# A change to a kernel

A Trainium2 kernel in raw Bass for eight cores. Each change is traced through the code before it is run; then its result is given, and at the end why.

## The inputs

From the reference program:

~~~python
D_MODEL = 1024
BATCH = 8
SEQ = 2048
DEPTH = 4
DEC_BATCH = 128
DEC_SEQ = 4
PAST_LEN = 16384
PAGE_SIZE = 128
EPS = 1e-6
N_A = (DEPTH + 1) // 2
N_B = DEPTH // 2
CHUNK = 128
D_V = 2 * D_MODEL
H_A = 8
HD_A = D_V // H_A
POOL_WINDOWS = (2, 4, 8, 16)
N_POOL_GROUPS = len(POOL_WINDOWS)
GD_B = D_MODEL // N_POOL_GROUPS
POOL_BUF = max(POOL_WINDOWS) - 1
D_FF = 2816
CONV_W = 3
kernel_name = "hybrid_gmlp_pool_convffn_step"
def setup_inputs(seed: int = 0) -> dict:
    key = jax.random.key(seed)
    ks = jax.random.split(key, 20)
    f32 = jnp.float32
    nrm = lambda k, shape, s: jax.random.normal(k, shape, f32) * s
    return {
        "x_prompt": nrm(ks[0], (BATCH, SEQ, D_MODEL), 1.0),
        "x_sample": nrm(ks[1], (DEC_BATCH, DEC_SEQ, D_MODEL), 1.0),
        "state_pool": nrm(ks[2], (N_B, DEC_BATCH, POOL_BUF, D_MODEL), 1.0),
        "state_ffn_conv": nrm(ks[3], (DEPTH, DEC_BATCH, CONV_W - 1, D_FF), 0.5),
        "norm_mix": 1.0 + nrm(ks[4], (DEPTH, D_MODEL), 0.05),
        "norm_ffn": 1.0 + nrm(ks[5], (DEPTH, D_MODEL), 0.05),
        "norm_final": 1.0 + nrm(ks[6], (D_MODEL,), 0.05),
        "w_in_a": nrm(ks[7], (N_A, D_MODEL, 2 * D_V), D_MODEL ** -0.5),
        "g_v_a": 1.0 + nrm(ks[8], (N_A, D_V), 0.05),
        "w_s_a": nrm(ks[9], (N_A, H_A, CHUNK, CHUNK), CHUNK ** -0.5),
        "b_s_a": 1.0 + nrm(ks[10], (N_A, H_A, CHUNK), 0.05),
        "w_out_a": nrm(ks[11], (N_A, D_V, D_MODEL), D_V ** -0.5),
        "w_pool_b": nrm(ks[12], (N_B, N_POOL_GROUPS, GD_B, GD_B), GD_B ** -0.5),
        "scale_b": 1.0 + nrm(ks[13], (N_B, D_MODEL), 0.1),
        "w_gate": nrm(ks[14], (DEPTH, D_MODEL, D_FF), D_MODEL ** -0.5),
        "w_val": nrm(ks[15], (DEPTH, D_MODEL, D_FF), D_MODEL ** -0.5),
        "conv_w": nrm(ks[16], (DEPTH, CONV_W, D_FF), CONV_W ** -0.5),
        "conv_b": nrm(ks[17], (DEPTH, D_FF), 0.01),
        "w_down": nrm(ks[18], (DEPTH, D_FF, D_MODEL), D_FF ** -0.5),
    }
~~~

## The kernel

This version passes the check below. Parts that the changes do not touch are left out, as marked.

~~~python
import numpy as np
from contextlib import ExitStack
import concourse.bass as bass
import concourse.mybir as mybir
from concourse.bass_utils import run_bass_kernel_spmd
F32 = mybir.dt.float32
BF16 = mybir.dt.bfloat16
I32 = mybir.dt.int32
AF = mybir.ActivationFunctionType
ALU = mybir.AluOpType
N_CORES = 8
D = 1024
DFF = 2816
DV = 2048
DEPTH = 4
SEQ = 2048
NSEQ = 16
NG = 2
NP = 1024
NS = 32
NT = NP + NS
TB = [0, 384, 768, 1056]
TW = [384, 384, 288]
TT = 384
KC = 8
FC = 22
# ... lines 27 to 35 left out
        self.reads = []
# ... lines 37 to 51 left out
class Eng:
# ... lines 53 to 68 left out
    def op(self, fn, reads=(), writes=(), dsem=None):
        best = {}
        def add(t, raw):
            k = t.sem.name
            if k not in best:
                best[k] = [t, raw]
            else:
                if best[k][0].val < t.val:
                    best[k][0] = t
                best[k][1] = best[k][1] or raw
        for r in reads:
            for o in r.overl:
                if o.last_write is not None:
                    add(o.last_write, True)
                if r.space == "ps":
                    for t in o.reads:
                        add(t, False)
        for w in writes:
            for o in w.overl:
                if o.last_write is not None:
                    add(o.last_write, False)
                for t in o.reads:
                    add(t, False)
# ... lines 92 to 95 left out
        ins = fn(self.h)
        self.nops += 1
        if dsem is not None:
            dsem.count += 16
            ins.then_inc(dsem.sem, 16)
            tick = Tick(dsem.sem, dsem.count, dict(self.know))
        else:
            self.count += 1
            ins.then_inc(self.sem, 1)
# ... lines 105 to 118 left out
def tiles_of(c0, c1):
    return [t for t in range(3) if TB[t] < c1 and c0 < TB[t + 1]]
def build_program():
# ... lines 122 to 156 left out
    with es:
# ... lines 158 to 167 left out
        def alloc(name, shape, dt, off=None, pieces=None):
            b = Buf()
            nb = int(np.prod(shape[1:])) * esz(dt)
            if off is None:
                off = cursor[0]
                cursor[0] = al(off + nb)
            assert off + nb <= base + ARENA_BYTES, (name, off + nb - base, ARENA_BYTES)
            b.t = nc.alloc_sbuf_tensor_at(name, list(shape), dt, offset=off)
            b.off, b.nb, b.end = off, nb, al(off + nb)
            b.r = {}
            if pieces is None:
                b.r[None] = Res(reg, "sb", off, off + nb, name)
            else:
                for key, lo, hi in pieces:
                    b.r[key] = Res(reg, "sb", off + lo * esz(dt), off + hi * esz(dt), f"{name}{key}")
            b.all = list(b.r.values())
            return b
        def virt(name, i):
            return Res(reg, "v_" + name, i, i + 1, f"{name}{i}")
        def grid(nrow):
            return [((k, tt), k * NT + TB[tt], k * NT + TB[tt + 1]) for k in range(nrow) for tt in range(3)]
        def slots(n, w):
            return [((i,), i * w, (i + 1) * w) for i in range(n)]
        xT = alloc("xT", [128, KC, NT], F32, pieces=grid(KC))
        ring = alloc("ring", [128, RING // 2], BF16, pieces=[])
# ... lines 193 to 195 left out
        onesb = alloc("onesb", [128, 128], BF16)
        epsb = alloc("epsb", [128, 1], F32)
        pvd = alloc("pvd", [128, KC, 12], F32)
        pvf = alloc("pvf", [128, FC, 16], F32, pieces=[((i,), i * 128, min((i + 1) * 128, FC * 16)) for i in range(3)])
        msmf = alloc("msmf", [32, 8, 32], F32)
        msmf.all = [virt("msmf", i) for i in range(8)]
        msmp = alloc("msmp", [32, 8, 32], BF16)
        brow = alloc("brow", [1, 2, 8, 32], BF16)
        brow.all = [virt("brow", i) for i in range(16)]
        browM = alloc("browM", [128, 2, 512], BF16)
        browM.all = [virt("browM", i) for i in range(16)]
        band = alloc("band", [128, 4, BANDW], BF16)
        zl = alloc("zl", [128, 2, D], BF16, pieces=slots(2, D))
        convhist = alloc("convhist", [128, DEPTH, FC, 2], F32,
                         pieces=[((l, f), (l * FC + f) * 2, (l * FC + f + 1) * 2) for l in range(DEPTH) for f in range(FC)])
        rstd = alloc("rstd", [128, NT], F32, pieces=[((tt,), TB[tt], TB[tt + 1]) for tt in range(3)])
        gfin = alloc("gfin", [128, D], F32, off=rstd.off)
        stg = alloc("stg", [128, 2, D], F32, pieces=slots(2, D))
        vstat = alloc("vstat", [128, 4, 4], F32, pieces=slots(4, 4))
        nwt = alloc("nwt", [128, 2], F32)
        ASb = alloc("ASb", [128, FC, 8, 6], F32, pieces=[((f,), f * 48, (f + 1) * 48) for f in range(FC)])
        cin = alloc("cin", [128, 3, 128], F32, pieces=slots(3, 128))
        cout = alloc("cout", [128, 3, 128], F32, pieces=slots(3, 128))
        junk = alloc("junk", [128, 1024], BF16)
        nws = alloc("nws", [128, 3, 4], F32, pieces=slots(3, 4))
        hst = alloc("hst", [128, 3, 4], F32, pieces=slots(3, 4))
        PH = cursor[0]
        hB = alloc("hB", [128, KC, NT], BF16, off=PH, pieces=grid(KC))
        UB = alloc("UB", [128, EC, NT], BF16, off=hB.end, pieces=grid(EC))
        gvb = alloc("gvb", [128, DV], F32, off=UB.end)
        wsf = alloc("wsf", [128, 8, 128], F32, off=gvb.end)
        wsp = alloc("wsp", [128, 2, 8 * 128], BF16, off=wsf.end, pieces=slots(2, 1024))
        vsb = alloc("vsb", [128, DV], F32, off=wsp.end, pieces=slots(2, 1024))
        vb = alloc("vb", [128, 2, DV], BF16, off=vsb.end, pieces=[((i, h), i * DV + h * 1024, i * DV + (h + 1) * 1024) for i in range(2) for h in range(2)])
        mT = alloc("mT", [128, FC, NT], BF16, off=hB.end, pieces=grid(FC))
        cb = alloc("cb", [128, 4, 384], F32, off=mT.end, pieces=slots(4, 384))
        cst = alloc("cst", [128, FC * 16], F32, off=mT.end)
        sqb = alloc("sqb", [128, 2, KC, 384], BF16, off=cb.end, pieces=[((i, k), (i * KC + k) * 384, (i * KC + k + 1) * 384) for i in range(2) for k in range(KC)])
        h47 = alloc("h47", [128, KC, 47], F32, off=sqb.end)
        pmB = alloc("pmB", [128, KC, NS], BF16, off=h47.end)
        sqx = alloc("sqx", [128, 2, 288], BF16, off=pmB.end, pieces=slots(2, 288))
        def sq_of(tt, kc):
            if tt == 2 and kc < 2:
                return sqx.t[:, kc, :], sqx.r[(kc,)]
            return sqb.t[:, tt % 2, kc, 0:TW[tt]], sqb.r[(tt % 2, kc)]
        xs = alloc("xs", [128, 3, D], F32, off=mT.end, pieces=slots(3, D))
        xq = alloc("xq", [128, 3, D], F32, off=UB.end, pieces=slots(3, D))
        ht = alloc("ht", [128, 3, D], BF16, off=xs.end, pieces=slots(3, D))
        gmix = alloc("gmix", [128, D], F32, off=ht.end)
        assert max(sqx.end, vb.end, gmix.end) <= base + ARENA_BYTES
        psum = es.enter_context(nc.psum_tensor("psum", [128, 4096], F32))
        bank_r = [Res(reg, "ps", b * 2048, (b + 1) * 2048, f"bank{b}") for b in range(8)]
        def bank(b, c0=0, c1=512):
            return psum[:, b * 512 + c0: b * 512 + c1]
        def mksem(n):
            return es.enter_context(nc.semaphore(n))
        es.enter_context(nc.Block())
        PE = Eng("pe", nc.tensor, mksem("s_pe"), self_safe=True)
        ACT = Eng("act", nc.scalar, mksem("s_act"))
        DVE = Eng("dve", nc.vector, mksem("s_dve"))
        POOL = Eng("pool", nc.gpsimd, mksem("s_pool"))
        SP = Eng("sp", nc.sync, mksem("s_sp"))
        dsems = []
        def newdsem(n):
            d = DmaSem(mksem(n))
            dsems.append(d)
            return d
        NRS = 10
        ring_sem = [newdsem(f"d_ring{i}") for i in range(NRS)]
        ring_v = [virt("ringsem", i) for i in range(NRS)]
        stg_ld = [newdsem(f"d_stgl{i}") for i in range(2)]
        stg_st = [newdsem(f"d_stgs{i}") for i in range(2)]
        xs_ld = [newdsem(f"d_xs{i}") for i in range(3)]
# ... lines 269 to 298 left out
        def pe(cost, fn, reads, writes):
            PE.op(fn, reads=reads, writes=writes)
            vt[0] += cost
# ... lines 302 to 316 left out
        def hold():
            b = nb()
            held.add(b)
# ... lines 320 to 325 left out
        for g in range(NG):
            for l in range(DEPTH):
                j = l // 2
                if l % 2 == 0:
                    for u in range(4):
                        plan(("U", g, l, u), w_in_a[j], u * 512, 512, KC)
                    for u in range(4):
                        plan(("V", g, l, u), w_in_a[j], DV + u * 512, 512, KC)
                    for q in range(4):
                        plan(("O", g, l, q), w_out_a[j], q * 256, 256, EC)
                else:
                    plan(("P", g, l), w_pool_b[j], 0, 256, KC)
                for u in range(6):
                    cw = min(512, DFF - u * 512)
                    plan(("G", g, l, u), w_gate[l], u * 512, cw, KC)
                    plan(("A", g, l, u), w_val[l], u * 512, cw, KC)
                for dc in range(KC):
                    plan(("D", g, l, dc), w_down[l], dc * 128, 128, FC)
# ... lines 344 to 375 left out
        POOL.op(lambda e: e.memset(onesb.t[:], 1.0), writes=onesb.all)
# ... lines 377 to 382 left out
        def xs_of(g, c):
            return (xq, c - 3, xq_ld) if g == 0 and 3 <= c < 6 else (xs, c % 3, xs_ld)
        def load_x(g, c, held_for=()):
            n = 128 if c < 8 else NS
            src = x_prompt[g * NP + c * 128:g * NP + (c + 1) * 128, :] if c < 8 else x_sample[g * NS:(g + 1) * NS, :]
# ... lines 388 to 404 left out
        def tr_pvd(e):
            for kc in range(KC):
                i = e.transpose(bank(7, kc * 16, kc * 16 + 11), vecs[0:11, kc * 128:(kc + 1) * 128], ident.t[0:11, 0:11])
            return i
        def pvd_part():
            PE.op(tr_pvd, reads=vec_r + stg_guard + ident.all, writes=[bank_r[7]])
            DVE.op(lambda e: e.tensor_copy(out=pvd.t[:, :, 0:11], in_=bank(7, 0, 128).rearrange("p (k c) -> p k c", c=16)[:, :, 0:11]),
                   reads=[bank_r[7]], writes=pvd.all)
        DVE.op(lambda e: e.tensor_copy(out=identB.t[:], in_=ident.t[:]), reads=ident.all, writes=identB.all)
        def rsqrt(n, k):
            vr = [vstat.r[(k,)]]
            x, y, t = vstat.t[0:n, k, 2:3], vstat.t[0:n, k, 3:4], nwt.t[0:n, 0:1]
            DVE.op(lambda e: e.tensor_scalar(out=y.bitcast(I32), in0=x.bitcast(I32), scalar1=-0.5, scalar2=float(0x5F3759DF), op0=ALU.mult, op1=ALU.add), reads=vr, writes=vr)
            for it, c in enumerate((-3.0, -12.0, -768.0)):
                DVE.op(lambda e: e.scalar_tensor_tensor(out=t, in0=y, scalar=x, in1=y, op0=ALU.mult, op1=ALU.mult), reads=vr, writes=nwt.all)
                DVE.op(lambda e: e.scalar_tensor_tensor(out=y, in0=t, scalar=c, in1=y, op0=ALU.add, op1=ALU.mult), reads=vr + nwt.all, writes=vr)
            DVE.op(lambda e: e.tensor_scalar(out=y, in0=y, scalar1=-1.0 / 8192, scalar2=None, op0=ALU.mult), reads=vr, writes=vr)
            return y, vr
        sflip = [0]
        def row_stats(n, src, srcr, width):
# ... lines 425 to 428 left out
            DVE.op(lambda e: e.tensor_scalar(out=vstat.t[0:n, k, 2:3], in0=vstat.t[0:n, k, 0:1], scalar1=EPS, scalar2=None, op0=ALU.add),
                   reads=[vstat.r[(k,)]], writes=[vstat.r[(k,)]])
            return rsqrt(n, k)
        def span(c):
            return c * 128, (128 if c < 8 else NS)
        def x_src(g, c):
            return x_prompt[g * NP + c * 128:g * NP + (c + 1) * 128, :] if c < 8 else x_sample[g * NS:(g + 1) * NS, :]
        def newton(bf, w):
            x, t, y = (bf.t[:, i, 0:w] for i in range(3))
            xr, tr, yr = ([bf.r[(i,)]] for i in range(3))
            DVE.op(lambda e: e.tensor_scalar(out=y.bitcast(I32), in0=x.bitcast(I32), scalar1=-0.5, scalar2=float(0x5F3759DF), op0=ALU.mult, op1=ALU.add), reads=xr, writes=yr)
            for c in (-3.0, -12.0, -768.0):
                DVE.op(lambda e: e.tensor_tensor(out=t, in0=y, in1=y, op=ALU.mult), reads=yr, writes=tr)
                DVE.op(lambda e: e.tensor_tensor(out=t, in0=t, in1=x, op=ALU.mult), reads=tr + xr, writes=tr)
                DVE.op(lambda e: e.scalar_tensor_tensor(out=y, in0=t, scalar=c, in1=y, op0=ALU.add, op1=ALU.mult), reads=tr + yr, writes=yr)
            DVE.op(lambda e: e.tensor_scalar(out=y, in0=y, scalar1=-1.0 / 8192, scalar2=None, op0=ALU.mult), reads=yr, writes=yr)
        def h_stat(g, tt):
# ... lines 446 to 451 left out
            DVE.op(lambda e: e.tensor_scalar(out=hst.t[:, 0, 0:3], in0=hst.t[:, 0, 0:3], scalar1=EPS, scalar2=None, op0=ALU.add), reads=[hst.r[(0,)]], writes=[hst.r[(0,)]])
            newton(hst, 3)
            for i, c in enumerate(cs):
                n = span(c)[1]
                bf, k, _ = xs_of(g, c)
                DVE.op(lambda e: e.scalar_tensor_tensor(out=ht.t[0:n, i, :], in0=bf.t[0:n, k, :], scalar=hst.t[0:n, 2, i:i + 1], in1=gmix.t[0:n, :], op0=ALU.mult, op1=ALU.mult),
                       reads=[bf.r[(k,)], hst.r[(2,)]] + gmix.all, writes=[ht.r[(i,)]])
        def h_mm(g, c):
# ... lines 460 to 463 left out
            def f(e):
                for kc in range(KC):
# ... lines 466 to 469 left out
            ACT.op(lambda e: e.activation(out=hB.t[:, :, col0:col0 + n], in_=pv[:, :, 0:n], func=AF.Copy),
                   reads=[bank_r[b], bank_r[b + 1]], writes=[hB.r[(kc, tt)] for kc in range(KC)])
# ... lines 472 to 474 left out
        def x_path(g, c):
# ... lines 476 to 479 left out
            def f(e):
                for kc in range(KC):
                    i = e.transpose(pv[:, kc, 0:n], stg.t[0:n, k, kc * 128:(kc + 1) * 128], ident.t[0:n, 0:n])
                return i
            pe(1.7, f, [stg.r[(k,)]] + ident.all, [bank_r[b], bank_r[b + 1]])
            tt = tiles_of(col0, col0 + n)[0]
            ACT.op(lambda e: e.activation(out=xT.t[:, :, col0:col0 + n], in_=pv[:, :, 0:n], func=AF.Copy),
                   reads=[bank_r[b], bank_r[b + 1]], writes=[xT.r[(kc, tt)] for kc in range(KC)])
        def y_path(g, c, given=None):
            col0, n = span(c)
            tt = tiles_of(col0, col0 + n)[0]
            b = npair()
            pv = psum[0:n, b * 512:b * 512 + 1024]
            def f(e):
                for kc in range(KC):
                    i = e.transpose(pv[:, kc * 128:(kc + 1) * 128], xT.t[:, kc, col0:col0 + n], ident.t[:])
                return i
            pe(1.7, f, [xT.r[(kc, tt)] for kc in range(KC)] + ident.all, [bank_r[b], bank_r[b + 1]])
            rs, rr = given or row_stats(n, pv, [bank_r[b], bank_r[b + 1]], D)
            bf, si, sem = (xs, c % 3, y_st) if given else (stg, c % 2, stg_st)
            DVE.op(lambda e: e.scalar_tensor_tensor(out=bf.t[0:n, si, :], in0=pv, scalar=rs, in1=gfin.t[0:n, :], op0=ALU.mult, op1=ALU.mult),
                   reads=[bank_r[b], bank_r[b + 1]] + rr + gfin.all, writes=[bf.r[(si,)]])
            dst = y_prompt[g * NP + col0:g * NP + col0 + 128, :] if c < 8 else y_sample[g * NS:(g + 1) * NS, :]
            SP.op(lambda e: e.dma_start(out=dst, in_=bf.t[0:n, si, :]), reads=[bf.r[(si,)]], dsem=sem[si])
        def token_stats(tt, toks, groups, sqv):
# ... lines 505 to 514 stand in the diff
            newton(nws, groups[-1][2])
# ... lines 516 to 527 stand in the diff
                   reads=[bank_r[b]] + epsb.all, writes=[rstd.r[(tt,)]])
            ACT.op(lambda e: e.activation(out=rstd.t[:, cs], in_=rstd.t[:, cs], func=AF.Exp, scale=-0.5), reads=[rstd.r[(tt,)]], writes=[rstd.r[(tt,)]])
        def norm_hB(tt, gidx, k0):
            cs = slice(TB[tt], TB[tt + 1])
            for kc in range(k0, k0 + 4):
                DVE.op(lambda e: e.scalar_tensor_tensor(out=hB.t[:, kc, cs], in0=xT.t[:, kc, cs], scalar=pvd.t[:, kc, gidx:gidx + 1],
                                                        in1=rstd.t[:, cs], op0=ALU.mult, op1=ALU.mult),
                       reads=[xT.r[(kc, tt)], rstd.r[(tt,)]] + pvd.all, writes=[hB.r[(kc, tt)]])
        def pool_tile(g, l, tt, done):
            j = l // 2
            sq0 = g * 8
            wp = ensure(("P", g, l))
            wpv = wp["view"]
            chunks = [c for c in range(9) if tiles_of(*((lambda a: (a[0], a[0] + a[1]))(span(c))))[0] == tt]
            def zv(c, ec, n=128):
                if c == 8:
                    return mT.t[0:NS, 18 + ec // 2, 768 + (ec % 2) * 128:768 + (ec % 2 + 1) * 128]
                return mT.t[0:n, 10 + ec, c * 128:(c + 1) * 128]
            def zr(c, ec):
                return mT.r[(18 + ec // 2, 2)] if c == 8 else mT.r[(10 + ec, c // 3)]
            def z_half(c, h):
                col0, n = span(c)
                b = nb()
                def f(e):
                    for q in range(2):
                        for cc in range(2):
                            kc = 4 * h + 2 * q + cc
                            i = e.matmul(bank(b, q * 256, (q + 1) * 256)[0:n, :], lhsT=hB.t[:, kc, col0:col0 + n], rhs=wpv[:, kc, :],
                                         start=(cc == 0), stop=(cc == 1))
                    return i
                pe(0.45, f, wp["res"] + [hB.r[(4 * h + q, tt)] for q in range(4)], [bank_r[b]])
                if c == 8:
                    out = mT.t[0:NS, 18 + 2 * h:20 + 2 * h, 768:1024]
                    inn = bank(b)[0:NS, :].rearrange("p (a b) -> p a b", b=256)
                else:
                    out = mT.t[:, 10 + 4 * h:14 + 4 * h, col0:col0 + 128]
                    inn = bank(b).rearrange("p (a b) -> p a b", b=128)
                ACT.op(lambda e: e.activation(out=out, in_=inn, func=AF.Copy, scale=nws.t[0:n, 2, c - 3 * tt:c - 3 * tt + 1]),
                       reads=[bank_r[b], nws.r[(2,)]], writes=[zr(c, 4 * h + q) for q in range(4)])
            def hist_load():
                POOL.op(lambda e: e.dma_start(out=mT.t[0:120, 18:22, 0:256], in_=state_pool[j, sq0 * 15:(sq0 + 8) * 15, :].rearrange("r (a b) -> r a b", b=256)),
                        writes=[mT.r[(18 + q, 0)] for q in range(4)], dsem=hist_sem)
            def hist_mm():
                b = nb()
                def f(e):
                    for kc in range(KC):
                        i = e.matmul(bank(b, kc * NS, (kc + 1) * NS), lhsT=mT.t[0:120, 18 + kc // 2, (kc % 2) * 128:(kc % 2 + 1) * 128],
                                     rhs=band.t[0:120, kc // 2, 304:304 + NS], start=True, stop=True)
                    return i
                pe(0.4, f, [mT.r[(18 + q, 0)] for q in range(4)] + band.all, [bank_r[b]])
                ACT.op(lambda e: e.activation(out=pmB.t[:, :, :], in_=bank(b, 0, KC * NS).rearrange("p (k c) -> p k c", c=NS), func=AF.Copy),
                       reads=[bank_r[b]], writes=pmB.all)
            def stats():
# ... lines 581 to 587 stand in the diff
                           reads=[xT.r[(kc, 2)] for kc in range(KC)] + pvd.all, writes=h47.all)
            def pool_rows():
                b = npair()
                def f(e):
                    for kc in range(KC):
                        i = e.transpose(psum[0:47, b * 512 + kc * 128:b * 512 + (kc + 1) * 128], h47.t[:, kc, :], ident.t[:])
                    return i
                pe(1.7, f, h47.all + ident.all, [bank_r[b], bank_r[b + 1]])
                ACT.op(lambda e: e.activation(out=stg.t[0:47, 1, :], in_=psum[0:47, b * 512:b * 512 + 1024], func=AF.Copy, scale=nws.t[0:47, 2, 3:4]),
                       reads=[bank_r[b], bank_r[b + 1], nws.r[(2,)]], writes=[stg.r[(1,)]])
                SP.op(lambda e: e.dma_start(out=pool_sample[j].rearrange("(s r) d -> s r d", r=15)[sq0:sq0 + 8, 11:15, :], in_=stg.t[15:47, 1, :]),
                      reads=[stg.r[(1,)]], dsem=stg_st[1])
                if g == NG - 1:
                    SP.op(lambda e: e.dma_start(out=pool_prompt[j, :, :], in_=stg.t[0:15, 1, :]), reads=[stg.r[(1,)]], dsem=stg_st[1])
            def o_mm(ec):
                gi = ec // 2
                c0 = 3 * tt
                mms = []
                rds = list(band.all)
                if tt > 0:
                    mms.append((0, 16, zv(c0 - 1, ec), band.t[:, gi, 128:144]))
                    rds.append(zr(c0 - 1, ec))
                elif g > 0:
# ... lines 611 to 620 left out
                if tt == 2:
                    mms.append((256, NS, zv(8, ec), band.t[0:NS, gi, 336:336 + NS]))
                    rds.append(zr(8, ec))
                    for cc in range(2):
                        kc = 2 * gi + cc
                        mms.append((256, NS, wpv[:, kc, (ec % 2) * 128:(ec % 2 + 1) * 128], pmB.t[:, kc, :]))
# ... lines 627 to 629 left out
                    for n, (off, w, lt, rh) in enumerate(mms):
                        i = e.matmul(bank(b, off, off + w), lhsT=lt, rhs=rh, start=(n == 0), stop=(n == len(mms) - 1), skip_group_check=True)
                    return i
                pe(0.3, f, rds, [bank_r[b]])
                cs = slice(TB[tt], TB[tt + 1])
                DVE.op(lambda e: e.scalar_tensor_tensor(out=xT.t[:, ec, cs], in0=bank(b, 0, TW[tt]), scalar=pvd.t[:, ec, 9 + j:10 + j], in1=xT.t[:, ec, cs],
                                                        op0=ALU.mult, op1=ALU.add),
                       reads=[bank_r[b], xT.r[(ec, tt)]] + pvd.all, writes=[xT.r[(ec, tt)]])
                square(ec, tt)
            def s_zlast():
                if tt == 0:
                    hist_load()
                if tt == 1:
                    hist_mm()
                if tt == 2:
                    after(6.0, pool_rows)
            def s_o(q):
                for ec in (2 * q, 2 * q + 1):
                    o_mm(ec)
                if q == 3 and tt == 2:
                    release(("P", g, l))
                    if g + 1 < NG:
# ... lines 652 to 658 stand in the diff
                after(8.0 + 1.0 * i, lambda c=c, h=h: z_half(c, h))
# ... lines 660 to 670 stand in the diff
            def s3():
                norm_hB(tt, gidx, 4)
                done()
            after(d0, s1)
            after(d0 + 1.5, s2)
            after(d0 + 4.6, lambda: norm_hB(tt, gidx, 0))
            after(d0 + 7.2, s3)
        def tile_done(g, l, tt, nxt, sid):
            if nxt[0] == "final":
                cs = range(3 * tt, 3 * tt + 3)
                if g + 1 < NG:
                    for c in cs:
# ... lines 683 to 693 stand in the diff
        def conv_state_load(g, l):
            r0 = g * 16
            for ci, f0, nf in blocks:
                SP.op(lambda e: e.dma_start(out=cin.t[0:nf * 16, ci, :], in_=state_ffn[l, r0:r0 + 16, f0 * 128:(f0 + nf) * 128].rearrange("r (f c) -> f r c", c=128)),
                      writes=[cin.r[(ci,)]], dsem=cin_ld[ci])
        def conv_state_turn():
            b = nb()
            def f(e):
                for ci, f0, nf in blocks:
                    i = e.transpose(bank(b, f0 * 16, (f0 + nf) * 16), cin.t[0:nf * 16, ci, :], ident.t[0:nf * 16, 0:nf * 16])
                return i
            pe(0.7, f, cin.all + ident.all, [bank_r[b]])
            ACT.op(lambda e: e.activation(out=ASb.t[:, :, :, 0:2], in_=bank(b, 0, FC * 16).rearrange("p (f s r) -> p f s r", s=8, r=2), func=AF.Copy),
                   reads=[bank_r[b]], writes=ASb.all)
        def conv_outputs(g, l):
            r0 = g * 16
            b = nb()
            def f(e):
                for ci, f0, nf in blocks:
                    i = e.transpose(bank(b, ci * 128, (ci + 1) * 128)[0:nf * 16, :], cst.t[:, f0 * 16:(f0 + nf) * 16], ident.t[:])
                return i
            pe(0.7, f, cst.all + ident.all, [bank_r[b]])
# ... lines 716 to 719 left out
            for ci, f0, nf in blocks:
                SP.op(lambda e: e.dma_start(out=conv_sample[l, r0:r0 + 16, f0 * 128:(f0 + nf) * 128].rearrange("r (f c) -> f r c", c=128), in_=cout.t[0:nf * 16, ci, :]),
# ... lines 722 to 733 left out
        def ws_turn():
            for hb in range(2):
# ... lines 736 to 742 left out
                DVE.op(lambda e: e.tensor_tensor(out=wsf.t[:, 4 * hb:4 * hb + 4, :], in0=bank(b).rearrange("p (a b) -> p a b", b=128),
# ... lines 744 to 755 left out
        def pvf_turn():
# ... lines 757 to 762 left out
            for ci, f0, nf in blocks:
                DVE.op(lambda e: e.tensor_copy(out=pvf.t[:, f0:f0 + nf, :], in_=bank(b, f0 * 16, (f0 + nf) * 16).rearrange("p (r f) -> p f r", f=nf)),
# ... lines 765 to 793 left out
        def gmlp(g, l, sid):
            j = l // 2
            sr0 = g * NS
            d0 = 26.0 if (g == 0 and l == 0) else 0.5
            after(d0, lambda: SP.op(lambda e: e.dma_start(out=gvb.t[:], in_=g_v_a[j].partition_broadcast(128)), writes=gvb.all, dsem=gvb_sem))
# ... lines 799 to 802 left out
            for us in ((0, 1), (2,), (3,)):
                for tt in range(3):
                    cs = slice(TB[tt], TB[tt + 1])
                    for ec in [4 * u + q for u in us for q in range(4)]:
                        require(("h", sid, tt))
# ... lines 808 to 810 left out
                        def f(e):
                            for kc in range(KC):
                                i = e.matmul(bank(b, 0, TW[tt]), lhsT=wu["view"][:, kc, q * 128:(q + 1) * 128], rhs=hB.t[:, kc, cs], start=(kc == 0), stop=(kc == KC - 1))
                            return i
                        pe(TW[tt] / 300.0, f, wu["res"] + [hB.r[(kc, tt)] for kc in range(KC)], [bank_r[b]])
                        ACT.op(lambda e: e.activation(out=UB.t[:, ec, cs], in_=bank(b, 0, TW[tt]), func=AF.Gelu_apprx_tanh),
# ... lines 817 to 824 left out
            def v_half(c, h):
                col0, n = span(c)
                tt = tiles_of(col0, col0 + n)[0]
                def f(e):
                    for u in (2 * h, 2 * h + 1):
                        for kc in range(KC):
                            i = e.matmul(psum[0:n, u * 512:(u + 1) * 512], lhsT=hB.t[:, kc, col0:col0 + n], rhs=wvs[u]["view"][:, kc, :], start=(kc == 0), stop=(kc == KC - 1))
                    return i
                pe(3.45, f, wvs[2 * h]["res"] + wvs[2 * h + 1]["res"] + [hB.r[(kc, tt)] for kc in range(KC)], bank_r[2 * h:2 * h + 2])
# ... lines 834 to 838 left out
            def vb_half(c, h):
                n = span(c)[1]
                hs = slice(h * 1024, (h + 1) * 1024)
                DVE.op(lambda e: e.tensor_tensor(out=vb.t[0:n, c % 2, hs], in0=vsb.t[0:n, hs], in1=gvb.t[0:n, hs], op=ALU.mult),
                       reads=[vsb.r[(h,)]] + gvb.all, writes=[vb.r[(c % 2, h)]])
            def v_stat(c):
# ... lines 845 to 847 left out
                DVE.op(lambda e: e.tensor_scalar(out=vstat.t[0:n, k, 2:3], in0=vstat.t[0:n, k, 0:1], scalar1=vstat.t[0:n, k, 1:2], scalar2=EPS, op0=ALU.add, op1=ALU.add), reads=vr, writes=vr)
# ... lines 849 to 852 left out
                else:
                    DVE.op(lambda e: e.tensor_scalar(out=msmp.t[:, :, :], in0=msmf.t[:, :, :], scalar1=vstat.t[0:NS, k, 3:4], scalar2=None, op0=ALU.mult),
                           reads=msmf.all + vr, writes=msmp.all)
            def v_out():
                so = stg.t[0:NS, :, :].rearrange("p a b -> p (a b)")
                DVE.op(lambda e: e.scalar_tensor_tensor(out=so, in0=vsb.t[0:NS, :], scalar=vstat.t[0:NS, 0, 3:4], in1=gvb.t[0:NS, :], op0=ALU.mult, op1=ALU.mult),
                       reads=vsb.all + [vstat.r[(0,)]] + gvb.all, writes=stg.all)
                SP.op(lambda e: e.dma_start(out=gmlp_v[j, sr0:sr0 + NS, :], in_=so), reads=stg.all, dsem=stg_st[0])
            def s_part(c):
# ... lines 862 to 864 left out
                def f(e):
                    if c < 8:
                        for m in range(4):
                            e.matmul(bank(4 + m), lhsT=onesb.t[32 * m:32 * m + 1, 0:128], rhs=browM.t[32 * m:32 * m + 1, j, :], start=True, stop=False, skip_group_check=True)
# ... lines 869 to 872 left out
                    for ec in range(EC):
                        o = bank(7, ec * NS, (ec + 1) * NS)
                        e.matmul(o, lhsT=vb.t[0:n, k, ec * 128:(ec + 1) * 128], rhs=msmp.t[0:NS, ec // 2, :], start=True, stop=False)
                        i = e.matmul(o, lhsT=onesb.t[0:1, 0:128], rhs=brow.t[0:1, j, ec // 2, :], start=False, stop=True)
                    return i
                rds = [vb.r[(k, 0)], vb.r[(k, 1)]] + onesb.all
# ... lines 879 to 883 left out
                else:
                    s_in, s_rd = bank(7).rearrange("p (a b) -> p a b", b=NS), [bank_r[7]]
                DVE.op(lambda e: e.tensor_tensor(out=UB.t[:, :, col0:col0 + n], in0=s_in, in1=UB.t[:, :, col0:col0 + n], op=ALU.mult),
# ... lines 887 to 902 left out
            def s_last():
                s_part(8)
                tags.add(("s8", sid))
# ... lines 906 to 911 left out
            def mm(dc, tt):
                if tt == 2:
                    require(("s8", sid))
                wu = ensure(("O", g, l, dc // 2))
                b = nb()
                cs = slice(TB[tt], TB[tt + 1])
                def f(e):
                    for ec in range(EC):
                        i = e.matmul(bank(b, 0, TW[tt]), lhsT=wu["view"][:, ec, (dc % 2) * 128:(dc % 2 + 1) * 128], rhs=UB.t[:, ec, cs], start=(ec == 0), stop=(ec == EC - 1))
                    return i
                pe(TW[tt] / 150.0, f, wu["res"] + [UB.r[(ec, tt)] for ec in range(EC)], [bank_r[b]])
                return b
            for half in range(2):
                for tt in range(3):
                    for dc in range(4 * half, 4 * half + 4):
                        residual(mm(dc, tt), dc, tt, "std")
                        if dc == 7:
                            tile_done(g, l, tt, ("std", 4 + l), sid + 1)
                        tick()
                release(("O", g, l, 2 * half))
                release(("O", g, l, 2 * half + 1))
        def require_all():
            while evq:
                evq.pop(0)[2]()
        def residual(b, dc, tt, sq):
# ... lines 937 to 942 stand in the diff
                sv, sr = sq_of(tt, dc)
                ACT.op(lambda e: e.activation(out=sv, in_=xT.t[:, dc, cs], func=AF.Square), reads=[xT.r[(dc, tt)]], writes=[sr])
                ACT.op(lambda e: e.activation(out=hB.t[:, dc, cs], in_=xT.t[:, dc, cs], func=AF.Copy, scale=pvd.t[:, dc, sq[1]:sq[1] + 1]), reads=[xT.r[(dc, tt)]] + pvd.all, writes=[hB.r[(dc, tt)]])
        def ffn(g, l, sid, nxt, from_pool):
            if from_pool:
                steps = [(fc, tt) for us in ((0, 1), (2,), (3,), (4,), (5,)) for tt in range(3) for u in us for fc in range(4 * u, min(4 * u + 4, FC))]
            else:
                steps = [(fc, tt) for tts in ((0, 1), (2,)) for u in (0, 1) for tt in tts for fc in range(4 * u, 4 * u + 4)]
                steps += [(fc, tt) for u in range(2, 6) for tt in range(3) for fc in range(4 * u, min(4 * u + 4, FC))]
            gv = {}
            def stage1(i):
                fc, tt = steps[i]
                require(("h", sid, tt))
                u = fc // 4
                wg, wa = ensure(("G", g, l, u)), ensure(("A", g, l, u))
                gb, ab = hold(), hold()
                gv[i] = ab
                nt = TW[tt]
                cs = slice(TB[tt], TB[tt + 1])
                fo = (fc % 4) * 128
                hr = [hB.r[(kc, tt)] for kc in range(KC)]
                h0 = 2 if tt else 0
                def mmx(w, b, halo, off):
                    hs = slice(TB[tt] - halo, TB[tt + 1])
                    def f(e):
                        for kc in range(KC):
                            ins = e.matmul(bank(b, off, off + halo + nt), lhsT=w["view"][:, kc, fo:fo + 128], rhs=hB.t[:, kc, hs], start=(kc == 0), stop=(kc == KC - 1))
                        return ins
                    rds = hr + ([hB.r[(kc, tt - 1)] for kc in range(KC)] if halo else [])
# ... lines 972 to 980 left out
                npr = nt if tt < 2 else NP - TB[2]
# ... lines 982 to 985 left out
                elif tt == 0:
# ... lines 987 to 990 left out
                cr = [cb.r[(cu,)]]
                ACT.op(lambda e: e.activation(out=cb.t[:, cu, 0:nt], in_=bank(gb, 2, 2 + nt), func=AF.Identity,
                                              bias=pvf.t[:, fc, 12 + l:13 + l], scale=pvf.t[:, fc, 3 * l + 2:3 * l + 3]),
                       reads=br + pvr, writes=cr)
                for s in (1, 0):
                    DVE.op(lambda e: e.scalar_tensor_tensor(out=cb.t[:, cu, 0:npr], in0=bank(gb, s, s + npr), scalar=pvf.t[:, fc, 3 * l + s:3 * l + s + 1],
                                                            in1=cb.t[:, cu, 0:npr], op0=ALU.mult, op1=ALU.add),
                           reads=br + cr + pvr, writes=cr)
                if tt == 2:
                    cv = cb.t[:, cu, npr:nt].rearrange("p (s t) -> p s t", t=4)
                    for s in (1, 0):
                        DVE.op(lambda e: e.scalar_tensor_tensor(out=cv, in0=ASb.t[:, fc, :, s:s + 4], scalar=pvf.t[:, fc, 3 * l + s:3 * l + s + 1],
                                                                in1=cv, op0=ALU.mult, op1=ALU.add),
                               reads=[ASb.r[(fc,)]] + cr + pvr, writes=cr)
                    DVE.op(lambda e: e.tensor_copy(out=convhist.t[:, l, fc, :], in_=bank(gb, npr, npr + 2)), reads=br, writes=[convhist.r[(l, fc)]])
            def stage2(i):
                fc, tt = steps[i]
                cu = i % 4
                nt = TW[tt]
                ACT.op(lambda e: e.activation(out=cb.t[:, cu, 0:nt], in_=cb.t[:, cu, 0:nt], func=AF.Silu), reads=[cb.r[(cu,)]], writes=[cb.r[(cu,)]])
                DVE.op(lambda e: e.tensor_tensor(out=mT.t[:, fc, TB[tt]:TB[tt + 1]], in0=cb.t[:, cu, 0:nt], in1=bank(gv[i], 0, nt), op=ALU.mult),
                       reads=[cb.r[(cu,)], bank_r[gv[i]]], writes=[mT.r[(fc, tt)]])
# ... lines 1013 to 1019 left out
            def mm(dc, tt):
                wu = ensure(("D", g, l, dc))
                b = nb()
                cs = slice(TB[tt], TB[tt + 1])
                def f(e):
                    for fc in range(FC):
                        i = e.matmul(bank(b, 0, TW[tt]), lhsT=wu["view"][:, fc, :], rhs=mT.t[:, fc, cs], start=(fc == 0), stop=(fc == FC - 1))
                    return i
                pe(TW[tt] / 109.0, f, wu["res"] + [mT.r[(fc, tt)] for fc in range(FC)], [bank_r[b]])
                return b
            ACT.op(lambda e: e.activation(out=cst.t[:, :].rearrange("p (f s r) -> p f s r", s=8, r=2), in_=ASb.t[:, :, :, 4:6], func=AF.Copy), reads=ASb.all, writes=cst.all)
            after(4.0, lambda: conv_outputs(g, l))
            if g == NG - 1:
                after(12.0, lambda: prompt_outputs(l))
            if nxt[0] == "pool":
                after(6.0, lambda: conv_state_load(g, l + 1))
                after(30.0, conv_state_turn)
            if nxt[0] == "final":
                after(1.0, lambda: SP.op(lambda e: e.dma_start(out=gfin.t[:], in_=norm_final[0].partition_broadcast(128)), writes=gfin.all, dsem=gfin_sem))
                if g + 1 < NG:
                    def hs(t):
                        h_stat(g + 1, t)
                        if t < 2:
                            for c in range(3 * t + 3, 3 * t + 6):
                                load_x(g + 1, c)
                    def hm(c):
                        h_mm(g + 1, c)
                        if c % 3 == 2:
                            tags.add(("h", sid + 1, c // 3))
                    after(0.4, lambda: load_gmix(SP))
                    for c in range(3):
                        after(5.0, lambda c=c: load_x(g + 1, c))
                    for t in range(3):
                        after(16.0 + 18.0 * t, lambda t=t: hs(t))
                    for c in range(9):
                        after(25.0 + 18.0 * (c // 3) + 3.0 * (c % 3), lambda c=c: hm(c))
            sq = {"final": "std" if g == NG - 1 else None, "std": "std", "pool": nxt}[nxt[0]]
            nh = 2 if nxt[0] == "pool" else 4
            for dc in range(nh):
                for tt in range(3):
                    residual(mm(dc, tt), dc, tt, sq)
                    tick()
                release(("D", g, l, dc))
            for tt in range(3):
                for dc in range(nh, 8):
                    residual(mm(dc, tt), dc, tt, sq)
                    if tt == 2:
                        release(("D", g, l, dc))
                    if dc == 7:
                        tile_done(g, l, tt, nxt, sid + 1)
                    tick()
        def first_stat(t):
            h_stat(0, t)
            if t == 0:
                for c in range(6, 9):
                    load_x(0, c)
                pump()
        def first_mm(c):
            h_mm(0, c)
            if c % 3 == 2:
                tags.add(("h", 0, c // 3))
        for t in range(3):
            at((0.0, 2.5, 9.5)[t], lambda t=t: first_stat(t))
# ... lines 1083 to 1091 left out
        sid = 0
        for g in range(NG):
            for l in range(DEPTH):
                if l % 2 == 0:
                    gmlp(g, l, sid)
                    sid += 1
                if l == DEPTH - 1:
                    nxt = ("final",)
                elif l % 2 == 0:
                    nxt = ("pool", l + 1)
                else:
                    nxt = ("std", l + 1)
                ffn(g, l, sid, nxt, l % 2 == 1)
                sid += 1
# ... lines 1106 to 1133 left out
def make_in_maps(inputs, n_cores=N_CORES):
# ... lines 1135 to 1147 left out
    xp = f(inputs["x_prompt"]); xs = f(inputs["x_sample"])
    sp = f(inputs["state_pool"]); sf = f(inputs["state_ffn_conv"])
    maps = []
    for c in range(n_cores):
        m = dict(shared)
        m["x_prompt"] = xp[c]
        m["x_sample"] = np.ascontiguousarray(xs[c * NSEQ:(c + 1) * NSEQ].reshape(NSEQ * 4, D))
# ... lines 1155 to 1173 left out
~~~

## The check

Each version is built for the chip and then run in the instruction-level simulator with its race detector on. The run must end, and the outputs must be finite and agree with the reference within bounds. A version can fail by a data race, a semaphore race, a deadlock, NaN or inf, wrong values, a read of memory that it has not written, or a refusal by the build. The simulator fills memory that was never written with NaN and refuses most reads of bytes that still belong to an earlier tile.

## Change 1, to the kernel above

~~~diff
--- before.py
+++ after.py
@@ -505,10 +505,10 @@
             b = nb()
             def f(e):
                 for i, t0, n in toks:
-                    for kc in range(KC):
-                        ins = e.matmul(bank(b, i, i + 1)[0:n, :], lhsT=sqv(kc)[0][:, t0 - TB[tt]:t0 - TB[tt] + n], rhs=onesb.t[:, 0:1], start=(kc == 0), stop=(kc == KC - 1))
+                    for kc in (5, 6, 7):
+                        ins = e.matmul(bank(b, i, i + 1)[0:n, :], lhsT=sqv(tt, kc)[0][:, t0 - TB[tt]:t0 - TB[tt] + n], rhs=onesb.t[:, 0:1], start=(kc == 5), stop=(kc == KC - 1))
                 return ins
-            pe(0.35 * len(toks), f, [sqv(kc)[1] for kc in range(KC)] + onesb.all, [bank_r[b]])
+            pe(0.15 * len(toks), f, [sqv(tt, kc)[1] for kc in (5, 6, 7)] + onesb.all, [bank_r[b]])
             for n, c0, c1 in groups:
                 DVE.op(lambda e: e.tensor_scalar(out=nws.t[0:n, 0, c0:c1], in0=bank(b, c0, c1)[0:n, :], scalar1=1.0 / D, scalar2=EPS, op0=ALU.mult, op1=ALU.add),
                        reads=[bank_r[b]], writes=[nws.r[(0,)]])
@@ -516,12 +516,24 @@
         def ssq_mm(b, tt, dcs):
             def f(e):
                 for dc in dcs:
-                    i = e.matmul(bank(b, 0, TW[tt]), lhsT=onesb.t[:], rhs=hB.t[:, dc, TB[tt]:TB[tt + 1]], start=(dc == 0), stop=(dc == KC - 1))
+                    i = e.matmul(bank(b, 0, TW[tt]), lhsT=onesb.t[:], rhs=hB.t[:, dc, TB[tt]:TB[tt + 1]], start=(dc == dcs[0]), stop=(dc == dcs[-1]))
                 return i
             pe(0.16 * len(dcs), f, [hB.r[(dc, tt)] for dc in dcs] + onesb.all, [bank_r[b]])
         def square(dc, tt):
             cs = slice(TB[tt], TB[tt + 1])
             ACT.op(lambda e: e.activation(out=hB.t[:, dc, cs], in_=xT.t[:, dc, cs], func=AF.Square), reads=[xT.r[(dc, tt)]], writes=[hB.r[(dc, tt)]])
+        def own(tt, dc):
+            return hB.t[:, dc, TB[tt]:TB[tt + 1]], hB.r[(dc, tt)]
+        def fold(tt, dc, sqv):
+            acc, ar = cb.t[:, 1 + tt, 0:TW[tt]], cb.r[(1 + tt,)]
+            v, r = sqv(tt, dc)
+            if dc == 1:
+                v0, r0 = sqv(tt, 0)
+                DVE.op(lambda e: e.tensor_tensor(out=acc, in0=v0, in1=v, op=ALU.add), reads=[r0, r], writes=[ar])
+            elif dc < 5:
+                DVE.op(lambda e: e.tensor_tensor(out=acc, in0=v, in1=acc, op=ALU.add), reads=[r, ar], writes=[ar])
+            else:
+                DVE.op(lambda e: e.tensor_tensor(out=v, in0=v, in1=acc, op=ALU.add), reads=[r, ar], writes=[r])
         def norm_rstd(b, tt):
             cs = slice(TB[tt], TB[tt + 1])
             ACT.op(lambda e: e.activation(out=rstd.t[:, cs], in_=bank(b, 0, TW[tt]), func=AF.Ln, bias=epsb.t[:, 0:1], scale=1.0 / D),
@@ -581,7 +593,7 @@
                 toks = [(i, c * 128, span(c)[1]) for i, c in enumerate(chunks)]
                 if tt == 2:
                     toks.append((3, NP - 15, 47))
-                token_stats(tt, toks, [(128, 0, 3)] if tt < 2 else [(128, 0, 2), (NS, 2, 3), (47, 3, 4)], lambda kc: sq_of(tt, kc))
+                token_stats(tt, toks, [(128, 0, 3)] if tt < 2 else [(128, 0, 2), (NS, 2, 3), (47, 3, 4)], sq_of)
                 if tt == 2:
                     T0 = NP - 15
                     DVE.op(lambda e: e.tensor_tensor(out=h47.t[:, :, :], in0=xT.t[:, :, T0:NT], in1=pvd.t[:, :, l:l + 1].broadcast_to([128, KC, 47]), op=ALU.mult),
@@ -652,7 +664,7 @@
                         ACT.op(lambda e: e.activation(out=zl.t[:, j, :].rearrange("p (a b) -> p a b", b=128), in_=mT.t[:, 10:18, 896:1024], func=AF.Copy),
                                reads=[mT.r[(10 + q, 2)] for q in range(8)], writes=[zl.r[(j,)]])
                 if q == 3:
-                    std_norm(tt, 4 + l, done, 2.0)
+                    std_norm(tt, 4 + l, done, 2.0, range(KC))
             after(2.5, stats)
             zs = [(c, h) for h in range(2) for c in chunks]
             for i, (c, h) in enumerate(zs):
@@ -660,11 +672,11 @@
             after(13.1, s_zlast)
             for q in range(4):
                 after(16.0 + 1.8 * q, lambda q=q: s_o(q))
-        def std_norm(tt, gidx, done, d0):
+        def std_norm(tt, gidx, done, d0, dcs):
             b = []
             def s1():
                 b.append(hold())
-                ssq_mm(b[0], tt, range(KC))
+                ssq_mm(b[0], tt, dcs)
             def s2():
                 norm_rstd(b[0], tt)
                 held.remove(b[0])
@@ -683,11 +695,11 @@
                         after(6.0 + 5.0 * (c % 3), lambda c=c: y_path(g, c))
                 else:
                     after(1.2, lambda: token_stats(tt, [(i, c * 128, span(c)[1]) for i, c in enumerate(cs)], [(128, 0, 3)] if tt < 2 else [(128, 0, 2), (NS, 2, 3)],
-                                                   lambda kc: (hB.t[:, kc, TB[tt]:TB[tt + 1]], hB.r[(kc, tt)])))
+                                                   own))
                     for c in cs:
                         after(1.3 + 2.0 * (c % 3), lambda c=c: y_path(g, c, (nws.t[0:span(c)[1], 2, c % 3:c % 3 + 1], [nws.r[(2,)]])))
             elif nxt[0] == "std":
-                std_norm(tt, nxt[1], lambda: tags.add(("h", sid, tt)), 2.5)
+                std_norm(tt, nxt[1], lambda: tags.add(("h", sid, tt)), 2.5, (5, 6, 7))
             else:
                 pool_tile(g, nxt[1], tt, lambda: tags.add(("h", sid, tt)))
         blocks = [(ci, ci * 8, min(8, FC - ci * 8)) for ci in range(3)]
@@ -937,6 +949,8 @@
             cs = slice(TB[tt], TB[tt + 1])
             DVE.op(lambda e: e.tensor_tensor(out=xT.t[:, dc, cs], in0=bank(b, 0, TW[tt]), in1=xT.t[:, dc, cs], op=ALU.add),
                    reads=[bank_r[b], xT.r[(dc, tt)]], writes=[xT.r[(dc, tt)]])
+            if sq and 2 <= dc < 7:
+                fold(tt, dc - 1, own if sq == "std" else sq_of)
             if sq == "std":
                 square(dc, tt)
             elif sq:
~~~

### Trace

1. The hunks, in order.
 - `token_stats`: contracts `kc in (5, 6, 7)` instead of 0..7, with `start=(kc == 5)`. It calls `sqv(tt, kc)` and reads three resources.
 - `ssq_mm`: start and stop follow `dcs[0]` and `dcs[-1]`.
 - New `own` returns the hB slice. New `fold` uses `cb.t[:, 1 + tt, 0:TW[tt]]` (slots 1, 2, 3) as an fp32 accumulator on DVE.
 - `stats` in `pool_tile` passes `sq_of` directly.
 - `std_norm` gains `dcs`. `s_o` passes `range(KC)`, and `tile_done` passes `(5, 6, 7)` for "std" and `own` for "final".
 - `residual`: for `2 <= dc < 7` and a true `sq`, calls `fold(tt, dc - 1, ...)`.

2. Is the algebra complete? At dc=2, `fold(1)` sets acc = s0+s1. At dc=3, 4 and 5 it adds s2, s3 and s4. At dc=6, `fold(5)` takes the else branch and s5 becomes s5+acc. No fold runs at dc=7. Tiles 5, 6 and 7 then hold (s0..s5), s6 and s7, which is every square once. Square 5 was written by `residual` at dc=5, before the fold at dc=6. This closes.

3. Do the matmul groups open and close properly? `token_stats` starts at 5 and stops at 7. Each token column is its own group, run to the end before the next one starts. `ssq_mm` over (5, 6, 7) starts at 5 and stops at 7, and over `range(KC)` at 0 and 7. The Trainium skill's PSUM page says the first matmul of a group overwrites and the later ones add. The o_mm path in `pool_tile` calls `square` without folding, so `range(KC)` is right there. This closes.

4. Are the new operands legal? `fold` is a DVE `tensor_tensor` add with two SBUF inputs starting at partition 0. It mixes bf16 and fp32, with output fp32 or bf16. There is no PSUM operand and no start-quadrant mismatch. In the else branch the output equals in0 exactly, not shifted. `sq_of(2, 0)` and `sq_of(2, 1)` give sqx of 288 columns, which equals `TW[2]`. This closes.

5. What else lives in cb slots 1 to 3? Offsets from `hB.end`: mT takes 22*1056*2 = 46464 bytes, so cb starts at 46464 and each slot is 1536 bytes. Relative to `mT.end`:
 - slot 1 is 1536..3072, slot 2 is 3072..4608, slot 3 is 4608..6144;
 - cst is 22*16*4 = 1408 bytes, inside slot 0, so `conv_outputs` is untouched;
 - xs is also at `mT.end`, 4096 bytes a slot: xs0 is 0..4096 and xs1 is 4096..8192.

 So xs0 covers slot 1 and the first 1024 bytes of slot 2, and xs1 covers the rest of slot 2 and all of slot 3.

6. What does the gMLP phase place there? UB ends at 33792, gvb at 41984, wsf at 46080, wsp at 50176, vsb at 58368 and vb at 66560. The accumulators span 48000..52608, over wsp and the front of vsb. The folds of `gmlp` come in the final `half` loop. wsp would serve the spatial matmul of the full chunks. `s_part(8)` uses msmp, vb and brow, and `mm` for tt=2 carries `require(("s8", sid))`. vb starts at 58368, clear of the accumulators. When `v_out` is issued lies in lines 887 to 911, left out. Nothing printed shows a clobber here.

7. Do FFN stages collide with the accumulators? `stage1` and `stage2` use slots i % 4, but the down-projection `mm` reads all FC rows of mT, so they are traced ahead of the residuals. Order on the same slot goes through `cb.r`. The "pool" case has nh=2, so its folds run inside the per-tile loop, and cst is in slot 0. h47 and pmB lie above sqb. This closes.

8. The remaining case is "final". `sq = {"final": "std" if g == NG - 1 else None, ...}`. For g=0, sq is None, `if sq and` fails and no fold runs, although xs loads are in flight then. For g=1, sq is "std" and folds run with nh=4. Trips:
 - first loop, dc 0..3 over tt 0..2: by its end slots 1, 2 and 3 each hold s0+s1+s2;
 - second loop, tt=0, dc 4, 5, 6: folds 3, 4 and 5 use slot 1, and dc=7 calls `tile_done(g, l, 0, ("final",), ...)`.

 Slots 2 and 3 must now survive until tt=1 and tt=2 reach their own folds 3, 4 and 5.

9. Does anything write xs in between? With g=1, `tile_done` takes the else branch: `after(1.3 + 2.0 * (c % 3), lambda c=c: y_path(g, c, (nws...)))`. In `y_path`, `bf, si, sem = (xs, c % 3, y_st) if given`, so chunk 0 writes xs0 and chunk 1 writes xs1, 1024 floats on all 128 partitions. These are due at 1.3 and 3.3 of the `vt` clock. One `mm(dc, 1)` adds 384/109 = 3.5 to `vt`, and `tick()` runs after each residual.
 The body of `tick` is left out, but the delays are small beside the 14 units of tile 1 and the further 10.6 of tile 2. Chunk 0 is thus issued about when tile 1 has done dc=4.

10. Follow the bytes. After tile 1's fold 3, `y_path(1, 0)` writes normalised y over columns 0..255 of slot 2, and `y_path(1, 1)` over columns 256..383 and all of slot 3. Tile 1's fold 4 (dc=5) then computes `acc = v + acc` on y values, and tile 2's fold 3 likewise. Could the tracker stop it? `op` compares overlapping `Res` ranges and adds waits, among them one for the fold's read after the y write and one for the fold's write after the y DMA has read xs. Ordering does not bring back the overwritten sum. No race follows.

11. What reaches the output? Tile 1 loses s0..s3, and tile 2 loses s0..s2 or more: close to half of the 1024 squares in the final mean. In their place stand signed y values of order 1, nearly cancelling over 128 partitions. The remaining squares keep the mean positive, so `newton` stays finite, and the scale is too large by roughly a factor of 1.4 for those tokens. The memory is written, so no NaN read arises.

12. Weighing: algebra, groups and operands hold, and the gMLP overlap shows no printed fault. The clobber in the last group's final layer comes from the program's trace order, not from timing on the chip, and hits y_prompt and y_sample for tiles 1 and 2. The forecast is a run that ends with finite but wrong outputs. The only doubt is the unseen `tick`.

Verdict before the run: it gives wrong values (chance of passing: 5 in 100).

### Result

The version read memory that it had not written, or went out of bounds.

~~~text
RuntimeError: Attempt to read data for sbuf tensor cb_78 (id: 42) accessed memory that's potentially conflicting with
  - xs_84 (line 175, 
~~~

## Trying a fix

Steps 8 to 10 found it. The read of `cb_78` (id 42) is a last-layer `fold` of tile 1 or 2, and `xs_84` is the y buffer overlapping slots 1 to 3. Line 175 belongs to `xs_84`, its allocation likely; there the message is cut.

~~~diff
--- before.py
+++ after.py
@@ -242,4 +242,6 @@
         xq = alloc("xq", [128, 3, D], F32, off=UB.end, pieces=slots(3, D))
         ht = alloc("ht", [128, 3, D], BF16, off=xs.end, pieces=slots(3, D))
+        accf = alloc("accf", [128, 4, 384], F32, off=xs.end, pieces=slots(4, 384))
+        accb = [cb]
         gmix = alloc("gmix", [128, D], F32, off=ht.end)
         assert max(sqx.end, vb.end, gmix.end) <= base + ARENA_BYTES
@@ -526,5 +528,5 @@
             return hB.t[:, dc, TB[tt]:TB[tt + 1]], hB.r[(dc, tt)]
         def fold(tt, dc, sqv):
-            acc, ar = cb.t[:, 1 + tt, 0:TW[tt]], cb.r[(1 + tt,)]
+            acc, ar = accb[0].t[:, 1 + tt, 0:TW[tt]], accb[0].r[(1 + tt,)]
             v, r = sqv(tt, dc)
             if dc == 1:
@@ -1069,4 +1071,6 @@
                         after(25.0 + 18.0 * (c // 3) + 3.0 * (c % 3), lambda c=c: hm(c))
             sq = {"final": "std" if g == NG - 1 else None, "std": "std", "pool": nxt}[nxt[0]]
+            if nxt[0] == "final" and g == NG - 1:
+                accb[0] = accf
             nh = 2 if nxt[0] == "pool" else 4
             for dc in range(nh):
~~~

In the last layer the sums move to `xs.end`, 12288 bytes above `mT.end`, so no y row touches them. The 6144 bytes equal the size of `ht` and end below `gmix.end`, so the arena does not grow. There `ht`, `gmix`, `sqb` and `vb` have no printed use left. Earlier layers keep `cb`. The remaining risks are a left-out user of that range, the gMLP overlap, and the bf16 rounding of the folded square; all look small. Chance of passing: 86 in 100.

The patched version passed the check.

The pass bears out the cause: with the last layer's sums in `accf` from `xs.end`, the refused read is gone and the outputs agree. The patch cures the fault, and gives up no part of the change, no overlap that the code shows and no arena space. Earlier layers still use `cb`, and no printed place there needs mending. That no left-out line uses the new range was a guess, which the run fits but does not prove in general. The patched version was not run on a chip.

## Why change 1 failed

The deciding rule stands in the check's statement and shows in the message: most reads of bytes that still belong to an earlier tile are refused. The kernel before change 1 also overlaps `cb` and `xs`, but there `cb` held only FFN temporaries, last used before the residuals. A chip would be harmed too: by the code, y values replace the sums (not run).

The trace in hindsight. Steps 8 to 10 found the clobber, and the byte ranges of steps 5 and 10 recount correctly. The outcome was misjudged from step 11 on. Its sentence "The memory is written, so no NaN read arises" holds as far as it goes, but the step took NaN as the only sign of a bad read. The check's own text also says that the simulator "refuses most reads of bytes that still belong to an earlier tile", and `cb` and `xs` are separate allocations made by `nc.alloc_sbuf_tensor_at` over the same offset. A `cb` read after an `xs` write with no `cb` write between them on those bytes is such a case, so the run stops before any value is compared. Step 12 then carried the mistake into "a run that ends with finite but wrong outputs". Step 11's estimate of about 1.4 describes a run that never got that far (not run). Step 10 rightly held that no race follows; order does not decide who owns the bytes.

To carry over. When a change keeps a value in a scratch buffer longer, list every buffer allocated at overlapping offsets that is written during the new lifetime. If one of them overwrites any of the kept bytes, the value is lost, and this checker refuses most later reads of those bytes under the old name before wrong values can show.
